# A change to a kernel

A Trainium2 kernel in raw Bass. Each change is traced through the code before it is run; then its result is given, and at the end why.

## The inputs

From the reference program:

~~~python
D_MODEL = 1024
BATCH = 1
SEQ = 512
DEPTH = 1
CHUNK = 64
MIX_W = D_MODEL
GLA_HEADS = 4
GLA_DV = MIX_W // 2 // GLA_HEADS
GLA_DK = GLA_DV // 2
GLA_QK_W = GLA_HEADS * GLA_DK
GLA_V_W = GLA_HEADS * GLA_DV
GLA_RANK = 16
GLA_GATE_NORM = 16.0
ATT_HEADS = 8
ATT_DH = (MIX_W - GLA_V_W) // ATT_HEADS
ATT_W = ATT_HEADS * ATT_DH
BAND_CHUNKS = 8
BAND = (BAND_CHUNKS + 1) * CHUNK
REL_CLIP = 128
PEER_HEADS = 8
N_KEYS = 128
N_EXPERTS = N_KEYS * N_KEYS
PEER_DK = 256
PEER_TOPK = 16
PEER_BLOCK = 128
PLE_DIM = 256
RMS_EPS = 1e-6
SPLIT_SIZES = (GLA_QK_W, GLA_QK_W, GLA_V_W, GLA_RANK, GLA_V_W, ATT_W, ATT_W, ATT_W)
SPLIT_POINTS = tuple(int(v) for v in np.cumsum(SPLIT_SIZES)[:-1])
IN_W = sum(SPLIT_SIZES)
kernel_name = 'hybrid_gla_bandattn_peer_ple'
_drawn_inputs = setup_inputs
def setup_inputs(seed: int = 0) -> dict:
    key = jax.random.key(seed)
    ks = jax.random.split(key, 20)
    nrm = jax.random.normal
    D = D_MODEL
    return {
        'x': nrm(ks[0], (BATCH, SEQ, D), jnp.float32),
        'p': nrm(ks[1], (DEPTH, BATCH, SEQ, PLE_DIM), jnp.float32),
        'norm_mix': 1.0 + 0.02 * nrm(ks[2], (DEPTH, D), jnp.float32),
        'w_in': nrm(ks[3], (DEPTH, D, IN_W), jnp.float32) * D ** -0.5,
        'gla_gate_w2': nrm(ks[4], (DEPTH, GLA_RANK, GLA_QK_W), jnp.float32) * GLA_RANK ** -0.5,
        'gla_gate_b': 0.1 * nrm(ks[5], (DEPTH, GLA_QK_W), jnp.float32),
        'gla_head_norm': 1.0 + 0.02 * nrm(ks[6], (DEPTH, GLA_DV), jnp.float32),
        'rel_bias': 0.1 * nrm(ks[7], (DEPTH, ATT_HEADS, 2 * REL_CLIP + 1), jnp.float32),
        'w_out': nrm(ks[8], (DEPTH, MIX_W, D), jnp.float32) * MIX_W ** -0.5,
        'norm_ffn': 1.0 + 0.02 * nrm(ks[9], (DEPTH, D), jnp.float32),
        'peer_wq': nrm(ks[10], (DEPTH, D, PEER_HEADS * PEER_DK), jnp.float32) * D ** -0.5,
        'peer_subkeys': nrm(ks[11], (DEPTH, PEER_HEADS, 2, N_KEYS, PEER_DK // 2), jnp.float32) * (PEER_DK // 2) ** -0.5,
        'peer_u': nrm(ks[12], (DEPTH, N_EXPERTS, D), jnp.float32) * D ** -0.5,
        'peer_v': nrm(ks[13], (DEPTH, N_EXPERTS, D), jnp.float32) * PEER_HEADS ** -0.5,
        'norm_ple': 1.0 + 0.02 * nrm(ks[14], (DEPTH, D), jnp.float32),
        'w_ple_gate': nrm(ks[15], (DEPTH, D, D), jnp.float32) * D ** -0.5,
        'w_ple': nrm(ks[16], (DEPTH, PLE_DIM, D), jnp.float32) * PLE_DIM ** -0.5,
        'final_norm': 1.0 + 0.02 * nrm(ks[17], (D,), jnp.float32),
    }
def setup_inputs(seed=0):
    import zlib
    import numpy as np
    out = dict(_drawn_inputs(seed))
    spreads = {}
    factors = {'gla_head_norm': 3.385,
     'rel_bias': 4.03,
     'norm_ple': 193.778,
     'final_norm': 23.755,
     'norm_ffn': 3.591}
    for name, (base, spread) in spreads.items():
        noise = np.random.default_rng([zlib.crc32(name.encode()), seed]).standard_normal(out[name].shape)
        drawn = base * np.exp(spread * noise) if base else spread * noise
        out[name] = __import__('jax').numpy.asarray(drawn.astype(out[name].dtype))
    for name, factor in factors.items():
        out[name] = (out[name] * factor).astype(out[name].dtype)
    return out
~~~

## The kernel

This version passes the check below. Parts that the changes do not touch are left out, as marked.

~~~python
import concourse.bass as bass
from concourse import mybir
from contextlib import ExitStack, contextmanager
F32 = mybir.dt.float32
F32R = mybir.dt.float32r
I32 = mybir.dt.int32
U32 = mybir.dt.uint32
ALU = mybir.AluOpType
ACT = mybir.ActivationFunctionType
AX = mybir.AxisListType
P = 128
SEQ, D = 512, 1024
NT, ND = SEQ // P, D // P
CHUNK = 64
NCH = SEQ // CHUNK
GLA_HEADS, GLA_DK, GLA_DV, RANK = 4, 64, 128, 16
ATT_HEADS, ATT_DH = 8, 64
# ... lines 18 to 21 left out
PH, NKEYS, TOPK = 8, 128, 16
# ... lines 23 to 29 left out
class Chip:
    def __init__(self, nc, ctx):
        self.nc, self.ctx, self.used, self.names = nc, ctx, [], []
    def sem(self, name):
        self.names.append(name)
        again = self.names.count(name)
        self.used.append(self.nc.alloc_semaphore(name if again == 1 else f"{name}_{again}"))
        return self.used[-1]
    @contextmanager
    def stage(self):
        before, self.used = self.used, []
# ... lines 41 to 45 left out
    def keep(self, name, shape, dt):
        return self.ctx.enter_context(self.nc.sbuf_tensor(name, shape, dt))
class Chain:
    def __init__(self, eng, sem):
        self.eng, self.sem, self.n = eng, sem, 0
# ... lines 51 to 54 left out
    def wait(self, n=None):
        self.eng.wait_ge(self.sem, self.n if n is None else n)
def three_pass(nc, out, ah, al, bh, bl, first, final, skip=False):
# ... lines 58 to 60 left out
class Norm:
    def __init__(self, c, mem, tag, gain):
        nc = c.nc
        self.nc, self.c, self.gain = nc, c, gain
        self.ssq, self.rms, self.rstd = [mem.enter_context(nc.sbuf_tensor(f"{n}_{tag}", [P, NT], F32))
                                         for n in ("ssq", "rms", "rstd")]
        self.s_ssq, self.s_rms, self.s_rstd, self.s_xn = [c.sem(f"{n}_{tag}") for n in ("ssq", "rms", "rstd", "xn")]
# ... lines 68 to 77 left out
    def scale(self, dve, t, out):
        dve.wait_ge(self.s_rstd, t + 1)
        self.nc.vector.scalar_tensor_tensor(out=out, in0=self.c.H[:, t, :], scalar=self.rstd[:, t:t + 1],
                                            in1=self.gain, op0=ALU.mult, op1=ALU.mult).then_inc(self.s_xn, 1)
class Flip:
    def __init__(self, c, tag, src, banks):
        self.nc, self.c, self.src, self.banks = c.nc, c, src, banks
        self.s_tr, self.s_hi, self.s_lo = c.sem(f"flipped_{tag}"), c.sem(f"flip_high_{tag}"), c.sem(f"flip_low_{tag}")
    def bank(self, t, g):
        return self.banks[(2 * t + g) % 4][:].rearrange("p (d t) -> p d t", d=4)
    def transpose(self, pe, t):
        for g in range(2):
            if t >= 2:
                pe.wait_ge(self.s_lo, 2 * t + g - 3)
# ... lines 92 to 95 left out
    def high(self, act, t):
        for g in range(2):
            act.wait_ge(self.s_tr, 2 * t + g + 1)
            self.nc.scalar.activation(self.c.XH[:, 4 * g:4 * g + 4, t * P:(t + 1) * P], self.bank(t, g),
                                      ACT.Copy).then_inc(self.s_hi, 1)
    def low(self, dve, t):
        for g in range(2):
            dve.wait_ge(self.s_hi, 2 * t + g + 1)
            a = (slice(None), slice(4 * g, 4 * g + 4), slice(t * P, (t + 1) * P))
            self.nc.vector.tensor_tensor(self.c.XL[a], self.bank(t, g), self.c.XH[a].bitcast(F32),
                                         ALU.subtract).then_inc(self.s_lo, 1)
# ... lines 107 to 122 stand in the diff
    def unit(cls, w, n):
        h, k = n // 4, 2 * (n % 4)
        return w.rearrange("(k p) n -> p k n", p=P)[:, k:k + 2, h * cls.HALF:(h + 1) * cls.HALF]
    def high(self, act, n):
        if n >= self.loaded:
            act.wait_ge(self.s_w[n % 4], 16 * (n // 4 + (n % 4 >= self.loaded)))
        self.nc.scalar.activation(self.wh[:, n, :], self.stage[n % 4][:], ACT.Copy).then_inc(self.s_hi, 1)
    def low(self, pool, n):
# ... lines 131 to 141 stand in the diff
                              d == 0, d == ND - 1)
        last.then_inc(made, 1)
class Columns:
    def __init__(self, c, mem, tag, source):
        nc = c.nc
        self.nc, self.c, self.source = nc, c, source
        self.stage = [mem.enter_context(nc.sbuf_tensor(f"wst_{tag}{i}", [P, ND, P], F32)) for i in range(4)]
        self.wh = [mem.enter_context(nc.sbuf_tensor(f"wh_{tag}{i}", [P, ND, P], F32R)) for i in range(2)]
        self.wl = [mem.enter_context(nc.sbuf_tensor(f"wl_{tag}{i}", [P, ND, P], F32R)) for i in range(2)]
        self.s_w = [c.sem(f"w_{tag}{i}") for i in range(4)]
        self.s_hi, self.s_lo, self.s_pe, self.s_out = [c.sem(f"{n}_{tag}") for n in ("whi", "wlo", "prod", "stored")]
    @staticmethod
    def tiles(eng, body, n0, n1):
# ... lines 155 to 159 left out
        if turns >= 2:
            with eng.Fori(0, turns) as i:
# ... lines 162 to 170 left out
    def load(self, sp, n, r, fills, cols=P):
        if not self.early(n, 4):
            sp.wait_ge(self.s_lo, n - 3)
        sp.dma_start(self.stage[r][:, :, 0:cols], self.source(n)).then_inc(self.s_w[r], 16)
    def high(self, act, n, r, fills, cols=P):
        act.wait_ge(self.s_w[r], fills * 16)
        if not self.early(n, 2):
            act.wait_ge(self.s_pe, n - 1)
        self.nc.scalar.activation(self.wh[r % 2][:, :, 0:cols], self.stage[r][:, :, 0:cols], ACT.Copy)\
            .then_inc(self.s_hi, 1)
    def low(self, pool, n, r, fills, cols=P):
        pool.wait_ge(self.s_hi, n + 1)
        self.nc.gpsimd.tensor_tensor(self.wl[r % 2][:, :, 0:cols], self.stage[r][:, :, 0:cols],
                                     self.wh[r % 2][:, :, 0:cols].bitcast(F32), ALU.subtract).then_inc(self.s_lo, 1)
    def product(self, pe, ps, n, r, cols=P, part=(0, ND)):
        if part[0] == 0:
            pe.wait_ge(self.s_lo, n + 1)
# ... lines 188 to 194 left out
    def keep(self, dve, ps, n, r, dst):
        dve.wait_ge(self.s_pe, n + 1)
        self.nc.vector.tensor_scalar(dst, ps, 1.0, None, ALU.mult).then_inc(self.s_out, 1)
def start(c, cols, x, gain_src, rel_bias, table):
    nc = c.nc
    with c.stage() as mem:
        gain = mem.enter_context(nc.sbuf_tensor("gain_mix", [P, D], F32))
# ... lines 202 to 204 left out
        s_x, s_g, s_t = [c.sem(f"x_loaded{t}") for t in range(NT)], c.sem("gain_loaded"), c.sem("table_loaded")
        s_eps, s_id = c.sem("eps_set"), c.sem("ident_steps")
        with nc.Block() as block:
            @block.sync
            def _(sp):
                for t in range(NT):
                    sp.dma_start(c.H[:, t, :], x[0, t * P:(t + 1) * P, :]).then_inc(s_x[t], 16)
                sp.dma_start(gain[:], gain_src).then_inc(s_g, 16)
# ... lines 213 to 239 left out
            def _(dve):
                nc.vector.memset(c.eps[:], EPS).then_inc(s_eps, 1)
                norm.invert(dve, 0, NT)
                dve.wait_ge(s_g, 16)
# ... lines 244 to 255 left out
def attention_inputs(c, cols, table):
    nc = c.nc
    W = 3 * P
    rows = nc.dram_tensor("rev_tables", (P, ATT_HEADS, W), F32, kind="Internal").ap()
    with c.stage() as mem:
# ... lines 261 to 264 left out
        with nc.Block() as block:
            @block.sync
            def _(sp):
                sp.wait_ge(s_rev, 3)
                sp.dma_start(rows, rev).then_inc(s_out, 16)
# ... lines 270 to 293 left out
def gla(c, ins):
    nc = c.nc
    NP = GLA_HEADS // 2
    with c.stage() as mem:
        def sb(name, shape, dt=F32):
            return mem.enter_context(nc.sbuf_tensor(name, shape, dt))
# ... lines 300 to 322 left out
        s_e, s_a, s_v = c.sem("gla_exps"), c.sem("gla_act"), c.sem("gla_dve")
# ... lines 324 to 338 left out
        with nc.Block() as block:
            @block.sync
            def _(sp):
# ... lines 342 to 345 left out
                for n in range(2):
                    sp.dma_start(c.early[:, n, :].rearrange("p (k n) -> p k n", k=2),
                                 RowWeights.unit(ins["w_out"][0], n)).then_inc(s_early, 16)
                sp.wait_ge(s_early, 32)
            @block.gpsimd
            def _(pool):
# ... lines 352 to 365 left out
                W = GLA_HEADS * GLA_DV
                for t in range(NT):
                    g = c.TOK[:, t, W:2 * W].rearrange("p (h e) -> p h e", e=GLA_DV)
                    nc.gpsimd.tensor_tensor(g, g, hn[:].unsqueeze(1).broadcast_to([P, GLA_HEADS, GLA_DV]),
                                            ALU.mult).then_inc(s_gg, 1)
            ALL_SET = 7 + NP
            @block.tensor
            def _(pe):
# ... lines 374 to 406 left out
                for n in range(NCH - 1):
                    for m in range(NP):
# ... lines 409 to 411 left out
                        rows = slice(CHUNK * (n % 2), CHUNK * (n % 2) + CHUNK)
# ... lines 413 to 417 left out
                for t in range(NT):
                    for h in range(GLA_HEADS):
# ... lines 420 to 424 left out
                        for half in range(2):
                            n = 2 * t + half
                            rows = slice(CHUNK * half, CHUNK * half + CHUNK)
# ... lines 428 to 433 left out
            def _(act):
# ... lines 435 to 457 left out
                gates = c.TOK[:, :, GLA_HEADS * GLA_DV:2 * GLA_HEADS * GLA_DV]
# ... lines 459 to 469 left out
            def _(dve):
# ... lines 471 to 489 left out
                for m in range(NP):
                    x = chunks(cum[:, m, :])
                    nc.vector.tensor_tensor(chunks(dm[:, m, :]), x, x[:, :, CHUNK // 2:CHUNK // 2 + 1]
                                            .broadcast_to([P, NCH, CHUNK]), ALU.subtract).then_inc(s_d, 1)
                for m in range(NP):
                    x = chunks(cum[:, m, :])
                    nc.vector.tensor_tensor(chunks(k4[:, m, :]), x[:, :, CHUNK - 1:CHUNK].broadcast_to([P, NCH, CHUNK]),
                                            x, ALU.subtract).then_inc(s_d, 1)
# ... lines 498 to 500 left out
                for m in range(NP):
                    nc.vector.scalar_tensor_tensor(out=q1[:, m, :], in0=Q[:, m, :], scalar=scale, in1=q1[:, m, :],
                                                   op0=ALU.mult, op1=ALU.mult).then_inc(s_qk, 1)
                    nc.vector.tensor_tensor(k1[:, m, :], K[:, m, :], k1[:, m, :], ALU.mult).then_inc(s_qk, 1)
                dve.wait_ge(s_e, 4)
                for m in range(NP):
                    nc.vector.tensor_tensor(k4[:, m, :], K[:, m, :], k4[:, m, :], ALU.mult).then_inc(s_k4, 1)
# ... lines 508 to 520 left out
                for n in range(NCH - 1):
                    for m in range(NP):
# ... lines 523 to 526 left out
                        nc.vector.scalar_tensor_tensor(
                            out=SS[:, m, n + 1, :], in0=SS[:, m, n, :], scalar=decay[:, m, n:n + 1],
                            in1=bank[4 + i % 4][:, 0:2 * GLA_DV], op0=ALU.mult, op1=ALU.add).then_inc(s_s, 1)
# ... lines 530 to 533 left out
                W = GLA_HEADS * GLA_DV
                for t in range(NT):
                    for h in range(GLA_HEADS):
                        cols = slice(h * GLA_DV, (h + 1) * GLA_DV)
                        nc.vector.scalar_tensor_tensor(
                            out=c.MIX[:, t, cols], in0=o_head(t, h), scalar=rstd[:, t * GLA_HEADS + h:t * GLA_HEADS + h + 1],
                            in1=c.TOK[:, t, W + h * GLA_DV:W + (h + 1) * GLA_DV], op0=ALU.mult,
                            op1=ALU.mult).then_inc(s_m, 1)
def band_attention(c, cols):
# ... lines 543 to 547 left out
    with c.stage() as mem:
        def sb(name, shape, dt=F32):
            return mem.enter_context(nc.sbuf_tensor(name, shape, dt))
# ... lines 551 to 569 left out
        with nc.Block() as block:
# ... lines 571 to 617 left out
            def _(dve):
                def biased(i):
# ... lines 620 to 625 left out
                    if far:
                        nc.vector.tensor_scalar(sc[i % 2][:, 0:far], ps_s[i % 2][:, 0:far], scale, c.BIAS[:, h, 0:1],
                                                ALU.mult, ALU.add).then_inc(s_sc, 1)
                    nc.vector.scalar_tensor_tensor(
                        out=sc[i % 2][:, far:far + n], in0=ps_s[i % 2][:, far:far + n], scalar=scale,
                        in1=c.BIAS[:, h, 2 * P - n:2 * P], op0=ALU.mult, op1=ALU.add).then_inc(s_sc, 1 if far else 2)
# ... lines 632 to 640 left out
                def output(t):
# ... lines 642 to 646 left out
                    nc.vector.tensor_tensor(
# ... lines 648 to 650 left out
                        ALU.mult).then_inc(s_o, 1)
# ... lines 652 to 668 left out
            def _(act):
                n = ATT_TILES + 1
                cols.high(act, n, n % 4, n // 4 + 1)
                for i, (t, h) in enumerate(steps):
# ... lines 673 to 677 left out
                    for n, half in work(i):
                        if half == 1 and n + 2 < IN_TILES:
                            cols.high(act, n + 2, (n + 2) % 4, (n + 2) // 4 + 1, width(n + 2))
            @block.gpsimd
            def _(pool):
                for n in range(ATT_TILES + 1, IN_TILES):
                    cols.low(pool, n, n % 4, n // 4 + 1, width(n))
# ... lines 685 to 688 left out
def mixer_output(c, w_out, gain_src, cols):
    nc = c.nc
    HALF = D // 2
    with c.stage() as mem:
        gain = mem.enter_context(nc.sbuf_tensor("gain_ffn", [P, D], F32))
        bank = [mem.enter_context(nc.psum_tensor(f"mb{i}", [P, SEQ], F32)) for i in range(8)]
# ... lines 695 to 701 stand in the diff
            return bank[(n + 4) % 8][:]
        with nc.Block() as block:
            @block.sync
            def _(sp):
                for n in range(2, 4):
                    w.load(sp, n)
                sp.dma_start(gain[:], gain_src).then_inc(s_g, 16)
# ... lines 709 to 712 left out
            def _(pe):
                mixed.transpose(pe, 0)
                mixed.transpose(pe, 1)
                for n, (half, t) in enumerate(units):
                    if half == 0:
                        pe.wait_ge(mixed.s_lo, 2 * t + 2)
                    w.product(pe, c, o_bank(n), half, t, s_o)
                    if n < 2:
                        mixed.transpose(pe, n + 2)
                for t in range(NT):
                    pe.wait_ge(norm.s_xn, t + 1)
# ... lines 724 to 733 stand in the diff
                    w.high(act, n)
                cols.tiles(act, lambda n, r, fills: cols.high(act, n, r, fills), 0, 2)
                for t in range(NT):
                    act.wait_ge(s_add, NT + t + 1)
                    norm.square(act, t, c.MIX[:, t, :])
                norm.root(act, 0, NT)
                for t in range(NT):
                    flip.high(act, t)
# ... lines 742 to 753 stand in the diff
                    nc.vector.tensor_tensor(h, h, o_bank(n), ALU.add).then_inc(s_add, 1)
                norm.invert(dve, 0, NT)
                dve.wait_ge(s_g, 16)
                for t in range(NT + 1):
                    if t < NT:
                        norm.scale(dve, t, c.MIX[:, t, :])
                    if t >= 1:
                        flip.low(dve, t - 1)
def queries(c, cols, subkeys, kt):
    nc = c.nc
    U, G = 2 * PH, PH // 2
    with c.stage() as mem:
        keys = mem.enter_context(nc.sbuf_tensor("keys", [P, U, P], F32))
        ps = [mem.enter_context(nc.psum_tensor(f"pq{i}", [P, SEQ], F32)) for i in range(2)]
        pk = [mem.enter_context(nc.psum_tensor(f"pk{i}", [P, SEQ], F32)) for i in range(G)]
# ... lines 769 to 795 left out
def key_scores(c, kt, u_tab):
    nc = c.nc
    U = 2 * PH
    with c.stage() as mem:
        ps = [mem.enter_context(nc.psum_tensor(f"ks{i}", [P, SEQ], F32)) for i in range(8)]
        s_sc, s_st, s_u = c.sem("scores"), [c.sem("scores_even"), c.sem("scores_odd")], c.sem("first_u_loaded")
        with nc.Block() as block:
# ... lines 803 to 807 left out
            def _(pe):
                for u in range(U):
                    if u >= 8:
                        pe.wait_ge(s_st[u % 2], (u - 8) // 2 + 1)
# ... lines 812 to 817 left out
            def _(act):
                for u in range(0, U, 2):
                    act.wait_ge(s_sc, u + 1)
                    nc.scalar.activation(c.SC[:, :, u, :], ps[u % 8][:].rearrange("p (t n) -> p t n", t=NT),
                                         ACT.Copy).then_inc(s_st[0], 1)
            @block.vector
            def _(dve):
                for u in range(1, U, 2):
                    dve.wait_ge(s_sc, u + 1)
                    nc.vector.tensor_copy(c.SC[:, :, u, :],
                                          ps[u % 8][:].rearrange("p (t n) -> p t n", t=NT)).then_inc(s_st[1], 1)
class Ahead:
    def __init__(self, c, mem, u_tab, count):
        nc = c.nc
        def sb(name, shape, dt=F32):
            return [mem.enter_context(nc.sbuf_tensor(f"{name}{j}", shape, dt)) for j in range(2)]
        def sem(name):
            return c.ctx.enter_context(nc.semaphore(name))
        self.nc, self.c, self.u_tab, self.count = nc, c, u_tab, count
        self.ust = [c.early[:, j, :] for j in range(2)]
        self.ut, self.gel = sb("au_t", [P, ND, P]), sb("a_gelu", [P, SEQ])
        self.uh, self.ul = sb("au_hi", [P, ND, P], F32R), sb("au_lo", [P, ND, P], F32R)
        self.tr = [mem.enter_context(nc.psum_tensor(f"a_tr{k}", [P, 4, P], F32)) for k in range(2)]
        self.pa = [mem.enter_context(nc.psum_tensor(f"a_acts{j}", [P, SEQ], F32)) for j in range(2)]
        self.s_u, self.s_st = [sem("a_u_loaded0"), sem("a_u_loaded1")], [sem("a_put_aside0"), sem("a_put_aside1")]
        self.s_tr, self.s_hi, self.s_lo = sem("a_transposed"), sem("a_high"), sem("a_low")
        self.s_act, self.s_gelu = sem("a_acts"), sem("a_gelu")
# ... lines 845 to 847 left out
    def flip(self, pe, h, j, first=False):
        if not first:
            pe.wait_ge(self.s_u[j], h * 16)
        if not (first and j == 0):
            pe.wait_ge(self.s_hi, h * 2 + j)
# ... lines 853 to 857 left out
    def acts(self, pe, h, j, first=False):
        pe.wait_ge(self.s_lo, h * 2 + (j + 1))
# ... lines 860 to 865 left out
    def high(self, act, h, j, first=False):
        act.wait_ge(self.s_tr, h * 2 + (j + 1))
        if not first:
            act.wait_ge(self.s_act, h * 2 + (j - 1))
        for k in range(2):
            self.nc.scalar.activation(self.ut[j][:, 4 * k:4 * k + 4, :], self.tr[k][:], ACT.Copy)
            last = self.nc.scalar.activation(self.uh[j][:, 4 * k:4 * k + 4, :], self.tr[k][:], ACT.Copy)
        last.then_inc(self.s_hi, 1)
    def gelu(self, act, h, j, first=False):
        act.wait_ge(self.s_act, h * 2 + (j + 1))
        if not first:
            act.wait_ge(self.s_st[j], h * 16)
        self.nc.scalar.activation(self.gel[j][:], self.pa[j][:], ACT.Gelu).then_inc(self.s_gelu, 1)
    def low(self, pool, h, j):
        pool.wait_ge(self.s_hi, h * 2 + (j + 1))
        self.nc.gpsimd.tensor_tensor(self.ul[j][:], self.ut[j][:], self.uh[j][:].bitcast(F32),
                                     ALU.subtract).then_inc(self.s_lo, 1)
    def put_aside(self, sp, h, j):
        sp.wait_ge(self.s_gelu, h * 2 + (j + 1))
        sp.dma_start(self.c.aside[bass.ds(h * 2 + j, 1)].rearrange("a p t -> p (a t)"),
                     self.gel[j][:]).then_inc(self.s_st[j], 16)
    def sync_step(self, sp, h, final=False):
# ... lines 888 to 891 left out
    def tensor_step(self, pe, h, first=False, final=False):
# ... lines 893 to 897 left out
    def scalar_step(self, act, h, first=False, final=False):
# ... lines 899 to 906 left out
def select_experts(c, ahead, steps):
    nc = c.nc
    U, NPAIR = 2 * PH, PH * TOPK
# ... lines 910 to 916 left out
    with c.stage() as mem:
        def sb(name, shape, dt=F32):
            return mem.enter_context(nc.sbuf_tensor(name, shape, dt))
# ... lines 920 to 939 left out
        s_iota, s_v, s_d, s_ex = c.sem("iota_cand_set"), c.sem("select_dve"), c.sem("gate_diffs"), c.sem("gate_exps")
        s_tr = c.sem("pairs_tr")
        with nc.Block() as block:
# ... lines 943 to 962 left out
            def _(dve):
                ch = Chain(dve, s_v)
                for t in range(NT):
# ... lines 966 to 1008 left out
                    nc.vector.tensor_tensor(ex[:, t, :, :], best[:], best[:, :, 0:1].broadcast_to([P, PH, TOPK]),
                                            ALU.subtract).then_inc(s_d, 1)
# ... lines 1011 to 1048 left out
            def _(pe):
# ... lines 1050 to 1056 left out
                pe.wait_ge(s_v, c.select_steps)
# ... lines 1058 to 1061 left out
                ahead.acts(pe, steps - 1, 1)
SELECT_STEPS = 16
EXTRA_STEPS = 2
N_AHEAD = 2 * (SELECT_STEPS + SEQ // 32 + EXTRA_STEPS)
GT_BLK = 64
NB = SEQ // GT_BLK
def dense_gates(c, ahead, h0, v_tab):
    nc = c.nc
    RING, SLOTS, Q = 32, 16, 4
    TURN = 2 * GT_BLK
    T = SEQ // TURN
    NQ = RING // Q
    PIECES = 4
    with c.stage() as mem:
        iota = mem.enter_context(nc.sbuf_tensor("iota_keys", [P, NKEYS], F32))
        oh2 = mem.enter_context(nc.sbuf_tensor("one_hot2", [P, SLOTS, NKEYS], F32))
        oh1 = mem.enter_context(nc.sbuf_tensor("gated_hot1", [P, SLOTS, NKEYS], F32))
        block1 = mem.enter_context(nc.sbuf_tensor("gate_block", [P, NKEYS, GT_BLK], F32))
# ... lines 1080 to 1085 stand in the diff
            with eng.Fori(1, T - 1) as i:
                body(i, False, False)
            body(T - 1, False, True)
        def steps(i, final):
            n = TURN // RING
            return [i * n + (h0 + k) for k in range(n + (EXTRA_STEPS if final else 0))]
        FINAL = h0 + SEQ // RING + EXTRA_STEPS - 1
        with nc.Block() as block:
            @block.gpsimd
            def _(pool):
                nc.gpsimd.iota(iota[:], [[1, NKEYS]], base=0, channel_multiplier=0,
                               allow_small_or_imprecise_dtypes=True).then_inc(s_iota, 1)
                with pool.Fori(0, SEQ // RING + EXTRA_STEPS) as i:
                    ahead.pool_step(pool, i + h0)
# ... lines 1100 to 1116 left out
            def _(pe):
                def turn(i, first, last):
                    for k, h in enumerate(steps(i, last)):
# ... lines 1120 to 1123 left out
                        for q in range(NQ):
                            g = k * NQ + q
                            pe.wait_ge(s_hot, i * (TURN // Q) + (g + 1))
                            if not (first and g < 4):
                                pe.wait_ge(s_st, i * (TURN // Q) + (g - 3))
# ... lines 1129 to 1142 left out
            def _(act):
                def turn(i, first, last):
                    for k, h in enumerate(steps(i, last)):
                        if k >= TURN // RING:
                            ahead.scalar_step(act, h, final=last and h == FINAL)
                            continue
                        for q in range(NQ):
                            g = k * NQ + q
                            b, o = divmod(g, GT_BLK // Q)
                            if o == 0 and not first:
                                act.wait_ge(s_dma[b], i * (16 * PIECES))
                            act.wait_ge(s_pe, i * (TURN // Q) + (g + 1))
                            nc.scalar.activation(blk[b][:, :, o * Q:(o + 1) * Q],
                                                 ps[q % 4][:].rearrange("p (t n) -> p n t", t=Q),
                                                 ACT.Copy).then_inc(s_st, 1)
                            if q == 2:
                                ahead.high(act, h, 1)
                            elif q == 4:
                                ahead.gelu(act, h, 0)
                            elif q == 6:
                                ahead.high(act, h + 1, 0)
                            elif q == 7:
                                ahead.gelu(act, h, 1)
# ... lines 1166 to 1176 stand in the diff
                            if not (last and h == FINAL):
                                ahead.load(sp, h + 1, j)
                            if k < TURN // RING:
# ... lines 1180 to 1198 stand in the diff
    G, B = 2, 4
    HALF = D // 2
    tag = "_r" if ready else "_f"
    with c.stage() as mem:
        def sb(name, shape, dt=F32):
            return mem.enter_context(nc.sbuf_tensor(name + tag, shape, dt))
        ust = c.ust
        vst = c.vst
        uh = [sb(f"u_hi{j}", [P, ND, P], F32R) for j in range(0 if ready else 2)]
        ul = [sb(f"u_lo{j}", [P, ND, P], F32R) for j in range(0 if ready else 2)]
        vh = [sb(f"v_hi{j}", [P, D], F32R) for j in range(B)]
        vl = [sb(f"v_lo{j}", [P, D], F32R) for j in range(B)]
        gst = [sb(f"g{j}", [P, NB, G * GT_BLK]) for j in range(2)]
        NG = B if ready else 2
        gel = [sb(f"gelu{j}", [P, SEQ]) for j in range(NG)]
        s_back, s_later = [c.sem(f"acts_back{j}") for j in range(B)], c.sem("later_loaded")
        hid = [sb(f"hid{j}", [P, SEQ]) for j in range(2)]
        hh = [sb(f"hid_hi{j}", [P, SEQ], F32R) for j in range(B)]
        hl = [sb(f"hid_lo{j}", [P, SEQ], F32R) for j in range(B)]
        tr = [] if ready else [mem.enter_context(nc.psum_tensor(f"ut{k}", [P, 4, P], F32)) for k in range(2)]
        pa = [] if ready else [mem.enter_context(nc.psum_tensor(f"acts{j}", [P, SEQ], F32)) for j in range(2)]
        NPO = 8 if ready else 4
        po = [mem.enter_context(nc.psum_tensor(f"outs{j}{tag}", [P, HALF], F32)) for j in range(NPO)]
        s_u = [c.sem(f"u_loaded{j}") for j in range(B)]
        s_vl = [c.sem(f"v_loaded{j}") for j in range(B)]
        s_g = [c.sem(f"g_loaded{j}") for j in range(2)]
        s_tr, s_uhi, s_ulo, s_act = c.sem("u_transposed"), c.sem("u_high"), c.sem("u_low"), c.sem("acts_made")
        s_gelu, s_hid, s_hh, s_hl = c.sem("gelu_done"), c.sem("hid_made"), c.sem("hid_high"), c.sem("hid_low")
        s_vh, s_vlo, s_out, s_acc = c.sem("v_high"), c.sem("v_low"), c.sem("outs_made"), c.sem("outs_added")
        outs = [(t, h) for t in range(NT) for h in range(2)]
        NO = len(outs)
        T = (n1 - n0) // B
        def turns(eng, body):
            body(0, True, False)
            with eng.Fori(1, T - 1) as i:
                body(i, False, False)
            body(T - 1, False, True)
        with nc.Block() as block:
            @block.sync
            def _(sp):
# ... lines 1239 to 1261 stand in the diff
                    sp.dma_start(dst, src).then_inc(s_later, 16)
                if later:
                    sp.wait_ge(s_later, 16 * len(later))
            @block.tensor
            def _(pe):
# ... lines 1267 to 1276 left out
                def acts(i, j, first):
# ... lines 1278 to 1284 left out
                def values(i, g, first):
                    pe.wait_ge(s_vlo, i * B + (G * g + G))
                    pe.wait_ge(s_hl, i * B + (G * g + G))
                    for o, (t, h) in enumerate(outs):
                        if not (first and g == 0 and o < NPO):
                            pe.wait_ge(s_acc, i * (2 * NO) + (g * NO + o - (NPO - 1)))
                        for k in range(G):
                            j = (G * g + k) % B
                            a, v = slice(t * P, (t + 1) * P), slice(h * HALF, (h + 1) * HALF)
                            last = three_pass(nc, po[o % NPO][:], hh[j][:, a], hl[j][:, a], vh[j][:, v], vl[j][:, v],
                                              k == 0, k == G - 1)
                        last.then_inc(s_out, 1)
                def turn(i, first, last):
                    if first and not ready:
                        flip(0, 0, True)
                    for j in range(B):
                        if not ready:
                            if not (last and j == B - 1):
                                flip(i, j + 1, first)
                            acts(i, j, first)
                        if j % G == G - 1 and not (first and j < G):
                            values(i, j // G - 1, first)
# ... lines 1307 to 1310 left out
            def _(act):
                def u_high(i, j, first):
                    act.wait_ge(s_tr, i * B + (j + 1))
                    if not (first and j < 2):
                        act.wait_ge(s_act, i * B + (j - 1))
# ... lines 1316 to 1323 stand in the diff
                def turn(i, first, last):
                    if first and not ready:
# ... lines 1326 to 1338 stand in the diff
                                act.wait_ge(s_hid, i * B + (j - 1))
                            nc.scalar.activation(gel[j % NG][:], pa[j % 2][:], ACT.Gelu).then_inc(s_gelu, 1)
                        act.wait_ge(s_hid, i * B + (j + 1))
                        nc.scalar.activation(hh[j][:], hid[j % 2][:], ACT.Copy).then_inc(s_hh, 1)
                turns(act, turn)
            @block.gpsimd
            def _(pool):
                def turn(i, first, last):
                    for j in range(B):
                        pool.wait_ge(s_vh, i * B + (j + 1))
                        nc.gpsimd.tensor_tensor(vl[j][:], vst[j][:], vh[j][:].bitcast(F32), ALU.subtract).then_inc(s_vlo, 1)
                turns(pool, turn)
            @block.vector
            def _(dve):
                def u_low(i, j, first):
                    for k in range(2):
                        dve.wait_ge(s_uhi, i * (2 * B) + (2 * j + k + 1))
                        d = slice(4 * k, 4 * k + 4)
                        last = nc.vector.tensor_tensor(ul[j % 2][:, d, :], tr[k][:], uh[j % 2][:, d, :].bitcast(F32),
                                                       ALU.subtract)
# ... lines 1359 to 1362 left out
                        H = c.H[:, t, h * HALF:(h + 1) * HALF]
                        nc.vector.tensor_tensor(H, H, po[o % NPO][:], ALU.add).then_inc(s_acc, 1)
                def turn(i, first, last):
                    if first and not ready:
                        u_low(0, 0, True)
# ... lines 1368 to 1384 stand in the diff
                            add(i, j // G - 1)
                    if last:
                        add(i, 1)
                turns(dve, turn)
def gated_embedding(c, w_gate, emb, w_emb, gain_ple, gain_final, out):
# ... lines 1390 to 1392 left out
    with c.stage() as mem:
        def sb(name, shape):
            return mem.enter_context(nc.sbuf_tensor(name, shape, F32))
# ... lines 1396 to 1400 left out
        w = RowWeights(c, mem, "gate", w_gate, c.vst)
# ... lines 1402 to 1407 left out
        with nc.Block() as block:
# ... lines 1409 to 1417 left out
            def _(pe):
# ... lines 1419 to 1431 left out
                def gates(n):
                    half, t = units[n]
                    if half == 0:
                        pe.wait_ge(flip.s_lo, 2 * t + 2)
# ... lines 1436 to 1479 left out
            def _(dve):
# ... lines 1481 to 1494 left out
                for n, (half, t) in enumerate(units):
                    if n < 2:
                        flip.low(dve, n + 2)
                    cols = slice(half * HALF, (half + 1) * HALF)
                    dve.wait_ge(s_sig, n + 1)
                    nc.vector.tensor_tensor(gate[n % 2][:], gate[n % 2][:], value[:, t, cols], ALU.mult).then_inc(s_mul, 1)
# ... lines 1501 to 1505 left out
def build(nc, ins, out):
    with ExitStack() as ctx:
        c = Chip(nc, ctx)
        c.H = c.keep("H", [P, NT, D], F32)
        c.XH = c.keep("XH", [P, ND, SEQ], F32R)
        c.XL = c.keep("XL", [P, ND, SEQ], F32R)
        c.ident = c.keep("ident", [P, P], F32)
# ... lines 1513 to 1518 stand in the diff
            if isinstance(n, int) and n == IN_TILES - 1:
                return w_in[:, :, GLR_COL:GLR_COL + RANK]
            u = in_unit(n)
            a = u * P + (0 if isinstance(u, int) and u < UG else RANK)
            return w_in[:, :, bass.ds(a, P)]
        with ExitStack() as mem:
            def sb(name, shape):
                return mem.enter_context(nc.sbuf_tensor(name, shape, F32))
            c.PROJ, c.GLR, c.TOK = sb("PROJ", [P, NU_IN * SEQ]), sb("GLR", [RANK, SEQ]), sb("TOK", [P, NT, 1536])
            with c.stage() as m2:
# ... lines 1529 to 1535 left out
        with ExitStack() as mem:
# ... lines 1537 to 1548 left out
            c.gates = nc.dram_tensor("gates", (NB, NKEYS, NKEYS, GT_BLK), F32, kind="Internal").ap()
            c.aside = nc.dram_tensor("acts_aside", (N_AHEAD, P, SEQ), F32, kind="Internal").ap()
            ahead = Ahead(c, mem, ins["peer_u"][0], N_AHEAD)
# ... lines 1552 to 1583 left out
~~~

## The check

Each version is built for the chip and then run in the instruction-level simulator with its race detector on. The run must end, and the outputs must be finite and agree with the reference within bounds. A version can fail by a data race, a semaphore race, a deadlock, NaN or inf, wrong values, a read of memory that it has not written, or a refusal by the build. The simulator fills memory that was never written with NaN and refuses most reads of bytes that still belong to an earlier tile.

## Change 1, to the kernel above

~~~diff
--- before.py
+++ after.py
@@ -107,16 +107,16 @@
 class RowWeights:
     N = ND
     HALF = D // 2
-    def __init__(self, c, mem, tag, w, stage, loaded=0):
+    def __init__(self, c, mem, tag, w, stage, loaded=0, by_vector=()):
         nc = c.nc
-        self.nc, self.stage, self.w, self.loaded = nc, stage, w, loaded
+        self.nc, self.stage, self.w, self.loaded, self.by_vector = nc, stage, w, loaded, by_vector
         self.wh = mem.enter_context(nc.sbuf_tensor(f"rw_hi_{tag}", [P, self.N, D], F32R))
         self.wl = mem.enter_context(nc.sbuf_tensor(f"rw_lo_{tag}", [P, self.N, D], F32R))
         self.s_w = [c.sem(f"rw_loaded_{tag}{i}") for i in range(4)]
-        self.s_hi, self.s_lo = c.sem(f"rw_high_{tag}"), c.sem(f"rw_low_{tag}")
+        self.s_hi, self.s_lo, self.s_lov = [c.sem(f"rw_{n}_{tag}") for n in ("high", "low", "low_dve")]
     def load(self, sp, n):
         if n >= 4:
-            sp.wait_ge(self.s_lo, n - 3)
+            self.wait_low(sp, n - 4)
         sp.dma_start(self.stage[n % 4][:].rearrange("p (k n) -> p k n", k=2),
                      self.unit(self.w, n)).then_inc(self.s_w[n % 4], 16)
     @classmethod
@@ -131,11 +131,18 @@
         pool.wait_ge(self.s_hi, n + 1)
         self.nc.gpsimd.tensor_tensor(self.wl[:, n, :], self.stage[n % 4][:], self.wh[:, n, :].bitcast(F32),
                                      ALU.subtract).then_inc(self.s_lo, 1)
+    def low_by_vector(self, dve, n):
+        dve.wait_ge(self.s_hi, n + 1)
+        self.nc.vector.tensor_tensor(self.wl[:, n, :], self.stage[n % 4][:], self.wh[:, n, :].bitcast(F32),
+                                     ALU.subtract).then_inc(self.s_lov, 1)
+    def wait_low(self, eng, n):
+        mine = [k for k in range(n + 1) if (k in self.by_vector) == (n in self.by_vector)]
+        eng.wait_ge(self.s_lov if n in self.by_vector else self.s_lo, len(mine))
     def product(self, pe, c, out, half, t, made):
         for d in range(ND):
             n = 4 * half + d // 2
             if d % 2 == 0 and t == 0:
-                pe.wait_ge(self.s_lo, n + 1)
+                self.wait_low(pe, n)
             cols = slice((d % 2) * self.HALF, (d % 2 + 1) * self.HALF)
             tok = slice(t * P, (t + 1) * P)
             last = three_pass(self.nc, out, c.XH[:, d, tok], c.XL[:, d, tok], self.wh[:, n, cols], self.wl[:, n, cols],
@@ -695,7 +702,7 @@
         staging = [c.early[:, j, :] for j in range(2)] + [c.SC[:, j].rearrange("p u n -> p (u n)")[:, 0:D] for j in range(2)]
         mixed, flip, norm = Flip(c, "att", c.MIX, bank[0:4]), Flip(c, "ffn", c.MIX, bank[4:8]), \
             Norm(c, mem, "ffn", gain[:])
-        w = RowWeights(c, mem, "out", w_out, staging, loaded=2)
+        w = RowWeights(c, mem, "out", w_out, staging, loaded=2, by_vector=(1, 3))
         s_g, s_o, s_add = c.sem("gain_ffn_loaded"), c.sem("out_made"), c.sem("out_added")
         units = [(half, t) for half in range(2) for t in range(NT)]
         def o_bank(n):
@@ -724,10 +731,12 @@
                     flip.transpose(pe, t)
             @block.scalar
             def _(act):
+                w.high(act, 0)
                 mixed.high(act, 0)
+                w.high(act, 1)
                 mixed.high(act, 1)
-                for n in range(4):
-                    w.high(act, n)
+                w.high(act, 2)
+                w.high(act, 3)
                 mixed.high(act, 2)
                 mixed.high(act, 3)
                 for n in range(4, w.N):
@@ -742,12 +751,17 @@
             @block.gpsimd
             def _(pool):
                 for n in range(w.N):
-                    w.low(pool, n)
+                    if n not in w.by_vector:
+                        w.low(pool, n)
                 cols.tiles(pool, lambda n, r, fills: cols.low(pool, n, r, fills), 0, 2)
             @block.vector
             def _(dve):
-                for t in range(NT):
-                    mixed.low(dve, t)
+                mixed.low(dve, 0)
+                w.low_by_vector(dve, 1)
+                mixed.low(dve, 1)
+                w.low_by_vector(dve, 3)
+                mixed.low(dve, 2)
+                mixed.low(dve, 3)
                 for n, (half, t) in enumerate(units):
                     dve.wait_ge(s_o, n + 1)
                     h = c.H[:, t, half * HALF:(half + 1) * HALF]
@@ -1080,6 +1094,7 @@
         blk = [c.SC[:].rearrange("p t u n -> p (t u n)").rearrange("p (n t) -> p n t", t=GT_BLK), block1[:]]
         ps = [mem.enter_context(nc.psum_tensor(f"dg{i}", [P, SEQ], F32)) for i in range(4)]
         s_iota, s_hot, s_pe, s_st = c.sem("iota_keys_set"), c.sem("one_hots"), c.sem("gates_made"), c.sem("gates_stored")
+        s_last = c.sem("last_block_first_piece_out")
         s_dma, s_v = [c.sem("gate_block_out0"), c.sem("gate_block_out1")], c.sem("first_v_loaded")
         def turns(eng, body):
             body(0, True, False)
@@ -1166,11 +1181,11 @@
                 turns(act, turn)
             @block.sync
             def _(sp):
-                def piece(i, b, n):
+                def piece(i, b, n, sem):
                     sp.wait_ge(s_st, i * (TURN // Q) + (b + 1) * (GT_BLK // Q))
                     rows = slice(n * NKEYS // PIECES, (n + 1) * NKEYS // PIECES)
                     sp.dma_start(c.gates[bass.ds(i * 2 + b, 1), :, rows, :].rearrange("a p n t -> p (a n t)"),
-                                 blk[b][:, rows, :].rearrange("p n t -> p (n t)")).then_inc(s_dma[b], 16)
+                                 blk[b][:, rows, :].rearrange("p n t -> p (n t)")).then_inc(sem, 16)
                 def turn(i, first, last):
                     for k, h in enumerate(steps(i, last)):
                         for j in range(2):
@@ -1180,19 +1195,27 @@
                                 ahead.put_aside(sp, h, j)
                             n = 2 * (k % 2) + j
                             if k in (2, 3):
-                                piece(i, 0, n)
+                                piece(i, 0, n, s_dma[0])
                             elif k >= 4:
-                                piece(i, 1, n)
+                                piece(i, 1, n, s_dma[1] if n else s_last)
+                                if n == 2:
+                                    for m in range(2):
+                                        sp.wait_ge(ahead.s_st[m], 16)
+                                    sp.wait_ge(s_dma[0], 16 * PIECES * T)
+                                    sp.wait_ge(s_last, 16)
+                                    sp.dma_start(c.first_acts, c.aside[0:2].rearrange("a p t -> p a t")).then_inc(s_v, 16)
+                                    sp.dma_start(c.first_gates, c.gates[:, :, 0:2, :].rearrange(
+                                        "b p i t -> p b (i t)")).then_inc(s_v, 16)
                             elif not first:
-                                piece(i - 1, 1, n)
+                                piece(i - 1, 1, n, s_dma[1])
                             if k >= TURN // RING:
                                 ahead.put_aside(sp, h, j)
-                for j in range(len(c.vst)):
-                    sp.dma_start(c.vst[j][:], v_tab[j * P:(j + 1) * P, :]).then_inc(s_v, 16)
+                for j in range(2):
+                    sp.dma_start(c.vst[j], v_tab[j * P:(j + 1) * P, :]).then_inc(s_v, 16)
                 turns(sp, turn)
-                sp.wait_ge(s_v, 16 * len(c.vst))
+                sp.wait_ge(s_v, 64)
                 for b in range(2):
-                    sp.wait_ge(s_dma[b], 16 * PIECES * T)
+                    sp.wait_ge(s_dma[b], 16 * (PIECES * T - b))
                     sp.wait_ge(ahead.s_st[b], 16 * (ahead.count // 2))
 def experts(c, u_tab, v_tab, n0, n1, ready, later=()):
     nc = c.nc
@@ -1239,23 +1262,25 @@
                 def loads(i, first, last):
                     for j in range(B):
                         n = i * B + (n0 + j)
-                        if ready:
+                        if ready and not (first and j < G):
                             if not first:
                                 sp.wait_ge(s_hid, i * B + (j - 3))
                             sp.dma_start(gel[j][:], c.aside[bass.ds(n, 1)].rearrange("a p t -> p (a t)"))\
                                 .then_inc(s_back[j], 16)
-                        else:
+                        elif not ready:
                             if not first:
                                 sp.wait_ge(s_tr, i * B + (j - 3))
                                 sp.dma_start(ust[j][:], u_tab[bass.ds(n * P, P), :]).then_inc(s_u[j], 16)
-                        if j % G == 0:
+                        if j % G == 0 and not (ready and first and j == 0):
                             if not first:
                                 sp.wait_ge(s_hid, i * B + (j - 2))
                             sp.dma_start(gst[j // G][:], c.gates[:, :, bass.ds(n, G), :].rearrange(
                                 "b p i t -> p b (i t)")).then_inc(s_g[j // G], 16)
                         if not first:
                             sp.wait_ge(s_vlo, i * B + (j - 3))
-                        if not (first and ready):
+                        if ready and first and j == G:
+                            sp.wait_ge(s_hid, G)
+                        if not (first and ready and j < G):
                             sp.dma_start(vst[j][:], v_tab[bass.ds(n * P, P), :]).then_inc(s_vl[j], 16)
                 turns(sp, loads)
                 for dst, src in later:
@@ -1316,8 +1341,8 @@
                     for k in range(2):
                         nc.scalar.activation(uh[j % 2][:, 4 * k:4 * k + 4, :], tr[k][:], ACT.Copy).then_inc(s_uhi, 1)
                 def v_high(i, j, first):
-                    if not (first and ready):
-                        act.wait_ge(s_vl[j], 16 * i + (0 if ready else 16))
+                    if not (first and ready and j < G):
+                        act.wait_ge(s_vl[j], 16 * i + (0 if ready and j < G else 16))
                     if not first:
                         act.wait_ge(s_out, i * (2 * NO) + (j // G - 1) * NO)
                     nc.scalar.activation(vh[j][:], vst[j][:], ACT.Copy).then_inc(s_vh, 1)
@@ -1326,13 +1351,12 @@
                         u_high(0, 0, True)
                     if first and ready:
                         v_high(0, 0, True)
+                        v_high(0, 1, True)
                     for j in range(B):
                         if not (last and j == B - 1) and not ready:
                             u_high(i, j + 1, first)
-                        if not (first and ready):
+                        if not (first and ready and j < G):
                             v_high(i, j, first)
-                        elif j + 1 < B:
-                            v_high(i, j + 1, first)
                         if not ready:
                             act.wait_ge(s_act, i * B + (j + 1))
                             if not (first and j < 2):
@@ -1368,17 +1392,19 @@
                     for j in range(B):
                         if not (last and j == B - 1) and not ready:
                             u_low(i, j + 1, first)
-                        if j % G == 0:
-                            dve.wait_ge(s_g[j // G], 16 * i + 16)
-                        if ready:
-                            dve.wait_ge(s_back[j], 16 * i + 16)
-                        else:
+                        here = ready and j < G
+                        if j % G == 0 and not (here and first):
+                            dve.wait_ge(s_g[j // G], 16 * i + (0 if here else 16))
+                        if ready and not (here and first):
+                            dve.wait_ge(s_back[j], 16 * i + (0 if here else 16))
+                        if not ready:
                             dve.wait_ge(s_gelu, i * B + (j + 1))
                         if not (first and j < 2):
                             dve.wait_ge(s_hl, i * B + (j - 1))
+                        acts, gates = (c.first_acts[:, j], c.first_gates) if here and first else (gel[j % NG][:], gst[j // G])
                         nc.vector.tensor_tensor(
-                            hid[j % 2][:].rearrange("p (b t) -> p b t", b=NB), gel[j % NG][:].rearrange("p (b t) -> p b t", b=NB),
-                            gst[j // G][:, :, (j % G) * GT_BLK:(j % G + 1) * GT_BLK], ALU.mult).then_inc(s_hid, 1)
+                            hid[j % 2][:].rearrange("p (b t) -> p b t", b=NB), acts.rearrange("p (b t) -> p b t", b=NB),
+                            gates[:, :, (j % G) * GT_BLK:(j % G + 1) * GT_BLK], ALU.mult).then_inc(s_hid, 1)
                         dve.wait_ge(s_hh, i * B + (j + 1))
                         nc.vector.tensor_tensor(hl[j][:], hid[j % 2][:], hh[j][:].bitcast(F32), ALU.subtract).then_inc(s_hl, 1)
                         if j % G == G - 1 and not (first and j < G):
@@ -1513,6 +1539,8 @@
         c.eps = c.keep("eps", [P, 1], F32)
         c.MIX = c.keep("MIX", [P, NT, D], F32)
         c.vst = [c.MIX[:, j, :] for j in range(4)]
+        c.first_gates = c.MIX[:, 2, :].rearrange("p (b n) -> p b n", b=NB)
+        c.first_acts = c.MIX[:, 3, :].rearrange("p (a t) -> p a t", a=2)
         c.early = c.keep("early", [P, 2, D], F32)
         w_in = ins["w_in"][0].rearrange("(k p) n -> p k n", p=P)
         def in_columns(n):
~~~

### Trace

1. Hunks in order.
 - `RowWeights`: adds `by_vector`, semaphore `s_lov`, `low_by_vector`, `wait_low`; `load` and `product` wait through `wait_low`.
 - `mixer_output`: `by_vector=(1, 3)`; reorders scalar-queue highs; the pool skips units 1 and 3; the vector queue gains two lows.
 - `dense_gates`: adds `s_last`; `piece` takes a semaphore; two new DMAs fill `c.first_acts` and `c.first_gates`; only `vst[0..1]` are preloaded; end waits change.
 - `experts`: `loads`, `v_high`, scalar `turn` and vector `turn` treat j = 0, 1 of the first ready turn specially.
 - `build`: `first_gates` is `MIX[:, 2, :]`, `first_acts` is `MIX[:, 3, :]`, the same bytes as `vst[2]` and `vst[3]`.

2. `wait_low` counts. With (1, 3), `s_lo` is raised for units 0, 2, 4, 5, 6, 7 and `s_lov` for 1, 3. Unit 0 waits `s_lo` 1; unit 2 waits 2; 4, 5, 6, 7 wait 3, 4, 5, 6; units 1 and 3 wait `s_lov` 1 and 2. Each equals the position of that unit in its engine's order. `load(4..7)` waits for lows 0..3: `s_lo` 1, `s_lov` 1, `s_lo` 2, `s_lov` 2. The low itself waited for `s_hi` at n + 1, so the high's read of the stage slot is also over. With `by_vector=()`, as in "gate", the list has n + 1 entries and `load` gets n - 3, the old values.

3. Does `product` lose cover because a later count no longer implies all earlier units? At t == 0 the loop visits d = 0, 2, 4, 6, so n = 0..3 in half 0 and 4..7 in half 1, each waited on individually. Later t follow on the same queue. Closed.

4. Can the mixer stall? Scalar order: w.high 0, mixed.high 0, w.high 1, mixed.high 1, w.high 2, w.high 3, mixed.high 2, 3. Vector order: mixed.low 0, low 1, mixed.low 1, low 3, mixed.low 2, 3.
 - w.high 0 and 1 have n < `loaded` and wait for nothing; gla ended with `sp.wait_ge(s_early, 32)`.
 - PE transposes 0 and 1 need nothing from these queues, since `t >= 2` is false.
 - low 1 needs `s_hi` 2: given after mixed.high 0, which needs only transpose 0.
 - low 3 needs `s_hi` 4, which needs loads 2 and 3, issued at the head of the sync queue.
 - Unit 0 of the product needs mixed lows 2 and weight lows 0..3; all precede mixed.low 2 on the vector queue. Only then comes transpose 2, whose waits 1 and 2 on `mixed.s_lo` are met. Unit 1 needs 4, given by mixed.low 1, and then transpose 3 runs.
 No circle appears.

5. Operands of `low_by_vector`: out `wl[:, n, :]` F32R in SBUF, two F32 SBUF inputs of 1024 elements, all starting at partition 0. `Flip.low` already writes F32R from this engine. Start quadrants agree, so the hang the Trainium skill gives for two Vector instructions with no wait needs quadrants that differ and does not arise.

6. `dense_gates` sync queue. T = 512 / 128 = 4, and steps give k = 0..3, plus k = 4, 5 in the last turn (i = 3). n = 2 * (k % 2) + j. Turn 0: k = 2, 3 store block 0 pieces 0..3. Turns 1..3: k = 0, 1 store the previous turn's b = 1 pieces. Turn 3, k = 4, 5: pieces 0..3 of b = 1, piece 0 on `s_last`. Totals: `s_dma[0]` 16 × 16 = 256; `s_dma[1]` 12 + 3 = 15, so 240; `s_last` 16. The end wait `16 * (PIECES * T - b)` gives 256 and 240. These match.

7. At n == 2 (k = 5, j = 0) the queue reads `c.gates[:, :, 0:2, :]`, all eight blocks, rows 0 and 1, which lie in piece 0 (rows 0..31). Even blocks: `s_dma[0]` at 256 is the full total, so all have landed. Block 7: `s_last` at 16. Blocks 1, 3, 5 have no explicit wait on `s_dma[1]`; does anything order them? The scalar queue at i = 3, b = 1, o == 0 does `act.wait_ge(s_dma[b], i * (16 * PIECES))`, which is 192, before refilling `blk[1]`. Piece(3, 1, 0) waits `s_st` at 3 × 32 + 32 = 128, reached only after that. Until then only the 12 earlier pieces can raise `s_dma[1]`, so 192 means all 12 in full. The order reaches the read through `s_st`.

8. Pieces 1 and 2 of block 7 may still be in flight. They write rows 32..63 and 64..95, disjoint from rows 0 and 1. Pieces of one block were already in flight together, interleaved in DRAM, in the version that passes, so interleaved but disjoint ranges were not reported there.

9. `c.aside[0:2]` waits `ahead.s_st[m]` at 16. Could a later `put_aside` fill that count? `gelu` waits `s_st[j]` at h * 16 before rewriting `gel[j]`, and `put_aside` waits for that gelu, so one store per semaphore is in flight. The first 16 belongs to h = 0. By h = 33 it is long past.

10. Shapes. `first_acts` is [128, 2, 512] against aside [2, 128, 512] turned to p a t. `first_gates` is [128, 8, 128] against [8, 128, 2, 64] turned to p b (i t). `s_v` gets two value loads and these two: 64, and the end waits 64. The new waits sit before `put_aside(FINAL, 0)` and depend only on DMAs already issued, so they cannot block themselves.

11. Ready `loads`, first turn. j = 0, 1: no DMA of `gel`, `gst[0]` or `vst`. j = 2: `gel[2]`, `gst[1]`, then `sp.wait_ge(s_hid, G)` (2), then `vst[2]`; j = 3: `gel[3]`, `vst[3]`. Does `vst[2]` overwrite gates still being read? Hid 0 and hid 1 are the only readers of `MIX[2]` and `MIX[3]`; each raises `s_hid` by completion, so 2 closes it for both slots.

12. Counts there. `s_vl[0..1]` first load in turn 1: `16 * i + 0` = 16. `s_vl[2..3]`: 16 in turn 0, 32 in turn 1. `s_back[0..1]` and `s_g[0]`: 16 at i = 1; `s_back[2..3]` and `s_g[1]`: 16 at i = 0. Turn 16 gives 256 for the first kind (16 loads) and 272 for the second (17). All agree.

13. Liveness of turn 0. Vector hid 0 has no wait now; it then waits `s_hh` 1. Scalar: v_high 0, 1, then `s_hid` 1, hh 0; j = 1 likewise. At j = 2 scalar waits `s_vl[2]`, released by `s_hid` 2, which is already out. Hid 2 needs `s_hl` 1, `s_g[1]`, `s_back[2]`, none of which depends on v_high 2. Highs stay in order 0, 1, 2, 3, so the pool's `s_vh` at j + 1 still names the right slot. PE `values(0, 0)` needs `s_vlo` 2 and `s_hl` 2.

14. Data: preloads are rows 0 and 1 of experts, with n0 hidden; the earlier preloading of `v_tab[j * P]` with no first-turn load implies n0 = 0. For not ready, `elif not ready`, `v_high` at `16 * i + 16` and the `s_gelu` wait reduce to the old code. `acts` and `gates` are local to the vector turn.

15. Weighing. No count or order failed. The riskiest new access is the DMA into `vst[2]` and `vst[3]` over `first_gates` and `first_acts`, closed by `sp.wait_ge(s_hid, G)`; next is the gates read, closed by `s_dma[0]`, `s_last` and the scalar queue's 192 wait. Hidden lines of the sync queue in the mixer and the semaphore budget stay unseen. The forecast is a pass.

Verdict before the run: it passes the check (chance of passing: 88 in 100).

### Result

The version passed the check.

## Why change 1 passed

A near version failed with a semaphore race:

~~~text
SemaphoreRace: SP (I-7636) waits for semaphore $114 gate_block_out1 >= 208, which can be met by SP (I-7621) (incremented it to 208) and also by SP (I-7631) (incremented it to 240): on hardware the wait may pass after either.
~~~

From that version to this one:

~~~diff
--- before.py
+++ after.py
@@ -1095,4 +1095,5 @@
         ps = [mem.enter_context(nc.psum_tensor(f"dg{i}", [P, SEQ], F32)) for i in range(4)]
         s_iota, s_hot, s_pe, s_st = c.sem("iota_keys_set"), c.sem("one_hots"), c.sem("gates_made"), c.sem("gates_stored")
+        s_last = c.sem("last_block_first_piece_out")
         s_dma, s_v = [c.sem("gate_block_out0"), c.sem("gate_block_out1")], c.sem("first_v_loaded")
         def turns(eng, body):
@@ -1181,9 +1182,9 @@
             @block.sync
             def _(sp):
-                def piece(i, b, n):
+                def piece(i, b, n, sem):
                     sp.wait_ge(s_st, i * (TURN // Q) + (b + 1) * (GT_BLK // Q))
                     rows = slice(n * NKEYS // PIECES, (n + 1) * NKEYS // PIECES)
                     sp.dma_start(c.gates[bass.ds(i * 2 + b, 1), :, rows, :].rearrange("a p n t -> p (a n t)"),
-                                 blk[b][:, rows, :].rearrange("p n t -> p (n t)")).then_inc(s_dma[b], 16)
+                                 blk[b][:, rows, :].rearrange("p n t -> p (n t)")).then_inc(sem, 16)
                 def turn(i, first, last):
                     for k, h in enumerate(steps(i, last)):
@@ -1195,17 +1196,17 @@
                             n = 2 * (k % 2) + j
                             if k in (2, 3):
-                                piece(i, 0, n)
+                                piece(i, 0, n, s_dma[0])
                             elif k >= 4:
-                                piece(i, 1, n)
+                                piece(i, 1, n, s_dma[1] if n else s_last)
                                 if n == 2:
                                     for m in range(2):
                                         sp.wait_ge(ahead.s_st[m], 16)
                                     sp.wait_ge(s_dma[0], 16 * PIECES * T)
-                                    sp.wait_ge(s_dma[1], 16 * (PIECES * (T - 1) + 1))
+                                    sp.wait_ge(s_last, 16)
                                     sp.dma_start(c.first_acts, c.aside[0:2].rearrange("a p t -> p a t")).then_inc(s_v, 16)
                                     sp.dma_start(c.first_gates, c.gates[:, :, 0:2, :].rearrange(
                                         "b p i t -> p b (i t)")).then_inc(s_v, 16)
                             elif not first:
-                                piece(i - 1, 1, n)
+                                piece(i - 1, 1, n, s_dma[1])
                             if k >= TURN // RING:
                                 ahead.put_aside(sp, h, j)
@@ -1215,5 +1216,5 @@
                 sp.wait_ge(s_v, 64)
                 for b in range(2):
-                    sp.wait_ge(s_dma[b], 16 * PIECES * T)
+                    sp.wait_ge(s_dma[b], 16 * (PIECES * T - b))
                     sp.wait_ge(ahead.s_st[b], 16 * (ahead.count // 2))
 def experts(c, u_tab, v_tab, n0, n1, ready, later=()):
~~~

The easiest place to break is the early read of `c.gates[:, :, 0:2, :]` while later pieces of the last block are still being stored. Rows 0 and 1 of block 7 come from piece 0, and its store must be known to have landed.

The near version counted it on the shared semaphore: `sp.wait_ge(s_dma[1], 16 * (PIECES * (T - 1) + 1))` = 208. Pieces 0, 1 and 2 had by then been issued, taking `gate_block_out1` to 208, 224 and 240. The message names the increments to 208 and 240 as both able to meet the wait. The Trainium skill's page "DMA: Bandwidth & Descriptors" gives the chip's reason: two DMAs in flight on one semaphore can fill a count before the first has landed.

Here piece 0 alone increments `s_last`, through `s_dma[1] if n else s_last`, and `sp.wait_ge(s_last, 16)` needs its whole increment. This queue's other counts of gate stores take full totals: `s_dma[0]` 256, and `16 * (PIECES * T - b)` = 240 for `s_dma[1]`. Blocks 1, 3 and 5 are ordered by the scalar queue's wait for 192 before it refills `blk[1]`, which precedes piece(3, 1, 0) through `s_st`. The pass is the simulator's; no chip was run.

The trace in hindsight. The forecast was right. Steps 6 and 7 decide it: the sole increment on `s_last`, the full totals, and the 192 wait for blocks 1, 3 and 5; step 11 closes the reuse of `vst[2]` and `vst[3]`. They do not state that waiting for piece 0 at 208 on `s_dma[1]`, with pieces 1 and 2 in flight on it, would race, which the near run shows.

Step 4 is false in "weight lows 0..3; all precede mixed.low 2 on the vector queue": only lows 1 and 3 are on that queue; 0 and 2 run on the pool queue. Its conclusion stands, since those two wait only for `s_hi`.

Step 14 inferred n0 = 0, and step 9's h = 33 and step 12's turn 16 rest on call arguments left out. The result settles, for the simulator, the doubt of step 8 about disjoint rows in flight and step 15's semaphore budget.

To carry over. When a change waits for one DMA out of several in flight, check that its semaphore has no other increment outstanding that is ordered neither after the wait nor after the increments the wait counts, or that the wait takes the full total; then recount every later wait on the semaphore that lost the increment.
